# A change to a kernel

A Trainium2 kernel in Tile. Each change is traced through the code before it is run; then its result is given, and at the end why.

## The inputs

From the reference program:

~~~python
D_MODEL = 1024
BATCH = 1
SEQ = 1024
DEPTH = 2
GRID_W = 64
CTX_LEN = 256
N_MIXERS = 2
N_HEADS = 16
N_KV_HEADS = 4
HEAD_DIM = D_MODEL // N_HEADS
GQA_GROUP = N_HEADS // N_KV_HEADS
Q_DIM = N_HEADS * HEAD_DIM
KV_DIM = N_KV_HEADS * HEAD_DIM
ROPE_AXIS_DIM = HEAD_DIM // 2
ROPE_THETA = 10000.0
ATTN_SCALE = HEAD_DIM ** -0.5
Q_BLOCK = 128
FOURIER_GROUPS = 4
N_GROUPS = 4
EXPERTS_PER_GROUP = 8
N_EXPERTS = N_GROUPS * EXPERTS_PER_GROUP
TOP_K_IN_GROUP = 2
D_EXPERT = D_MODEL // 2
MOE_BLOCK = 128
N_ATTN_LAYERS = (DEPTH + N_MIXERS - 1) // N_MIXERS
N_FOURIER_LAYERS = DEPTH // N_MIXERS
EPS = 1e-6
kernel_name = 'hybrid_attn_fourier_hmoe_dit'
_drawn_inputs = setup_inputs
def setup_inputs(seed: int = 0) -> dict:
    key = jax.random.key(seed)
    ks = jax.random.split(key, 21)
    nrm = lambda k, shape, s: jax.random.normal(k, shape, jnp.float32) * s
    return {
        'x': nrm(ks[0], (BATCH, SEQ, D_MODEL), 1.0),
        'c': nrm(ks[1], (BATCH, D_MODEL), 1.0),
        'ctx': nrm(ks[2], (BATCH, CTX_LEN, D_MODEL), 1.0),
        'c_ctx': nrm(ks[3], (D_MODEL,), 1.0),
        'w_mod': nrm(ks[4], (DEPTH, D_MODEL, 6 * D_MODEL), 0.5 * D_MODEL ** -0.5),
        'b_mod': nrm(ks[5], (DEPTH, 6 * D_MODEL), 0.02),
        'norm_mix': 1.0 + nrm(ks[6], (DEPTH, D_MODEL), 0.02),
        'norm_ffn': 1.0 + nrm(ks[7], (DEPTH, D_MODEL), 0.02),
        'attn_w_qkv': nrm(ks[8], (N_ATTN_LAYERS, D_MODEL, Q_DIM + 2 * KV_DIM), D_MODEL ** -0.5),
        'attn_q_norm': 1.0 + nrm(ks[9], (N_ATTN_LAYERS, HEAD_DIM), 0.02),
        'attn_k_norm': 1.0 + nrm(ks[10], (N_ATTN_LAYERS, HEAD_DIM), 0.02),
        'attn_w_o': nrm(ks[11], (N_ATTN_LAYERS, Q_DIM, D_MODEL), Q_DIM ** -0.5),
        'fourier_w_o': nrm(ks[12], (N_FOURIER_LAYERS, D_MODEL, D_MODEL), D_MODEL ** -0.5),
        'moe_w_rg': nrm(ks[13], (DEPTH, D_MODEL, N_GROUPS), D_MODEL ** -0.5),
        'moe_b_rg': nrm(ks[14], (DEPTH, N_GROUPS), 0.01),
        'moe_w_re': nrm(ks[15], (DEPTH, D_MODEL, N_EXPERTS), D_MODEL ** -0.5),
        'moe_b_re': nrm(ks[16], (DEPTH, N_EXPERTS), 0.01),
        'moe_w1': nrm(ks[17], (DEPTH, N_EXPERTS, D_MODEL, D_EXPERT), D_MODEL ** -0.5),
        'moe_w3': nrm(ks[18], (DEPTH, N_EXPERTS, D_MODEL, D_EXPERT), D_MODEL ** -0.5),
        'moe_w2': nrm(ks[19], (DEPTH, N_EXPERTS, D_EXPERT, D_MODEL), D_EXPERT ** -0.5),
        'final_norm': 1.0 + nrm(ks[20], (D_MODEL,), 0.02),
    }
def setup_inputs(seed=0):
    import zlib
    import numpy as np
    out = dict(_drawn_inputs(seed))
    spreads = {}
    factors = {'ctx': 5.332,
     'norm_mix': 7.958,
     'norm_ffn': 3.563,
     'attn_q_norm': 8.0,
     'attn_k_norm': 8.0,
     'moe_b_rg': 6.341,
     'moe_b_re': 6.064,
     'final_norm': 2.953}
    for name, (base, spread) in spreads.items():
        noise = np.random.default_rng([zlib.crc32(name.encode()), seed]).standard_normal(out[name].shape)
        drawn = base * np.exp(spread * noise) if base else spread * noise
        out[name] = __import__('jax').numpy.asarray(drawn.astype(out[name].dtype))
    for name, factor in factors.items():
        out[name] = (out[name] * factor).astype(out[name].dtype)
    return out
~~~

## The kernel

This version passes the check below. Parts that the changes do not touch are left out, as marked.

~~~python
import math
from contextlib import ExitStack, contextmanager, nullcontext
import numpy as np
import concourse.bass as bass
import concourse.tile as tile
from concourse import mybir
from concourse.masks import make_identity
from concourse._compat import with_exitstack
F32 = mybir.dt.float32
F32R = mybir.dt.float32r
BF = mybir.dt.bfloat16
I32 = mybir.dt.int32
AF = mybir.ActivationFunctionType
OP = mybir.AluOpType
# ... lines 15 to 17 left out
P = 128
D = 1024
# ... lines 20 to 31 left out
DE = 512
EPS = 1e-6
CAP = 104
# ... lines 35 to 64 left out
    r = []
    for _ in range(2):
        b = v.astype(np.float32).view(np.uint32).astype(np.uint64)
        b = (b + 0x7FF + ((b >> 12) & 1)) & 0xFFFFF000
        r.append(b.astype(np.uint32).view(np.float32))
        v = v - r[-1]
    return r
def host_tables():
    f = np.float32
    half = 16
    inv = (f(10000.0) ** (-np.arange(half, dtype=f) / f(half))).astype(f)
    t = token_order()
    ar = (t // 64).astype(f)[:, None] * inv
    ac = (t % 64).astype(f)[:, None] * inv
    rc = np.concatenate([np.cos(ar), np.cos(ar), np.cos(ac), np.cos(ac)], 1).astype(f)
    rs = np.concatenate([-np.sin(ar), np.sin(ar), -np.sin(ac), np.sin(ac)], 1).astype(f)
    n = np.arange(512)
    ang = 2.0 * np.pi * ((n[:, None] * n[None, :]) % 1024) / 1024.0
    pc, ps = np.cos(ang) / 512.0, np.sin(ang) / 512.0
    sgn = 1.0 - 2.0 * (n % 2)
    c0 = ((sgn - 1.0) / 512.0)[None]
    m = np.arange(P)
    an2 = 2.0 * np.pi * ((m[:, None] * (m[None, :] + 1)) % 256) / 256.0
    cc, cs = np.cos(an2), np.sin(an2)
    cc[:, 127] *= 0.5
    ce = np.zeros((36, 4, P))
    ci = np.zeros((36, 4))
    ca = np.zeros((P, 4, 4))
    for i in range(4):
        ce[i, i] = ce[32 + i, i] = -sgn[:P] * np.where(m == 127, 0.5, 1.0)
        ci[i, i] = ci[32 + i, i] = 1.0
        ca[:, i, i] = 1.0
    alt = np.zeros((P, 2))
    alt[:, 0] = -sgn[:P] / 512.0
    r = {"rope_c": rc, "rope_s": rs, "dft_c0": c0, "dft_ce": ce, "dft_ci": ci, "dft_ca": ca, "dft_alt": alt,
         "dft_msk": (m[:, None] > 0)}
    r["dft_pc"] = pc
    for k, v in (("ps", ps), ("cc", cc), ("cs", cs)):
        r[f"dft_{k}h"], r[f"dft_{k}l"] = two_parts(v)
    return {k: v.astype(f) for k, v in r.items()}
class Ctx:
    def pool(self, st, name, bufs, side=None, psum=False):
        kw = {"space": PSUM} if psum else {}
        if side:
            kw["side"] = side
        return st.enter_context(self.tc.tile_pool(name=name, bufs=bufs, reuse_waits="tile", **kw))
@contextmanager
def behind(g, ins, engine=mybir.EngineType.SP):
    cur = g.nc.cur_bb.bb.instructions
    last = cur[-1]
    yield
    for i in cur[next(k for k in range(len(cur) - 1, -1, -1) if cur[k] is last) + 1:]:
        if i.engine == engine:
            g.tc.add_manual_dep(i, ins.name, mybir.DependencyInfo(mybir.DependencyClass.Sync, mybir.DependencyReason.DATA),
                                reason="behind")
def rsqrt(g, pool, dst, src, scale, shape, tag, pw=False):
    nc = g.nc
    v, a = (pool.tile([P] + shape[1:], F32, name=tag + x)[:shape[0]] for x in "va")
    nc.vector.tensor_scalar(v, src, scale, EPS, OP.mult, OP.add)
    if pw:
        g.pow = nc.gpsimd.tensor_tensor(dst, v, g.mhalf.to_broadcast(shape), OP.pow).ins
    else:
        nc.scalar.activation(a, v, AF.Sqrt)
        nc.vector.reciprocal(dst, a)
# ... lines 129 to 135 stand in the diff
class Place:
    def __init__(self, get, rows=False):
        self.get, self.rows = get, rows
    def tile(self, shape, dt, name):
        return self.get()
def set_raws(g, more=()):
    g.raws = list(more) + [g.raw] * 2
def load_piece(g, src, k, eng=None, order="(k p) n -> p k n"):
    t = raw_tile(g)
    eng = eng or g.nc.sync
    src = src.rearrange(order, p=P)
    ts = t if isinstance(t, list) else [t]
    k //= len(ts)
    for i, v in enumerate(ts):
        g.piece = eng.dma_start(v.rearrange("p (k n) -> p k n", k=k), src[:, k * i:k * i + k]).ins
    return t
def split_piece(g, t, hp, dst=None, lo_eng=None):
    nc = g.nc
    if dst is None:
        h, l = hp.tile([P, 2048], F32R, name="wh"), hp.tile([P, 2048], F32R, name="wl")
    else:
        h, l = dst[:, 0], dst[:, 1]
    nc.scalar.copy(h, t)
    (lo_eng or nc.vector).tensor_sub(l, t, h)
    return h, l
def mm3(nc, out, lh, ll, wh, wl, start, stop):
    nc.tensor.matmul(out, lh, wh, start=start, stop=False)
    nc.tensor.matmul(out, lh, wl, start=False, stop=False)
    nc.tensor.matmul(out, ll, wh, start=False, stop=stop)
def adaln_setup(g):
    nc = g.nc
    with g.tc.tile_pool(name="ada0", bufs=1) as p, g.tc.tile_pool(name="ada0p", bufs=1, space=PSUM) as pp:
        c16 = p.tile([16, P], F32, name="c16")
        nc.sync.dma_start(c16[0:8], g.a["c"].rearrange("o (k p) -> (o k) p", p=P))
        nc.sync.dma_start(c16[8:16], g.a["c_ctx"].rearrange("(k p) -> k p", p=P))
        pt = pp.tile([P, 16], F32, name="pt")
        nc.tensor.transpose(pt, c16, g.ident[:16, :16])
        nc.vector.memset(g.scol, 0.0)
        nc.scalar.activation(g.scol[:, :, 0:2].rearrange("p k c -> p c k"), pt.rearrange("p (c k) -> p c k", c=2), AF.Silu)
def adaln_group(g, l, gi, pp, wk, conds=1, tag=None, after=False):
    nc = g.nc
    box = {}
    def piece(k):
        if k == 0:
            box["ps"] = pp.tile([P, 512], F32, name="adap")
            b = g.a["b_mod"][l:l + 1, 2048 * gi:2048 * gi + 2048]
            for c in range(conds):
                nc.sync.dma_start(g.bm[c:128:32], b.rearrange("o (j n) -> (o j) n", j=4))
        ps = box["ps"]
        src = g.a["w_mod"][l, k * P:(k + 1) * P, 2048 * gi:2048 * gi + 2048]
        if after and k < 3:
            with g.tc.issue_after(g.qs_load.ins):
                w = load_piece(g, src, 1)
        else:
            w = load_piece(g, src, 1)
        for j in range(4):
            nc.tensor.matmul(ps[32 * j:32 * j + 32], g.scol[:, k], w[:, 512 * j:512 * j + 512],
                             start=(k == 0), stop=(k == KD - 1))
    def fin():
        row = wk.tile([P, 512], F32, name="adar", tag=tag or "adar")
        nc.vector.tensor_add(row, box["ps"], g.bm)
        return row
    return [lambda k=k: piece(k) for k in range(KD)] + [fin]
def adaln_store(g, l, gi, row):
    g.nc.sync.dma_start(g.mod[l][0:1, 2048 * gi:2048 * gi + 2048].rearrange("o (j n) -> (o j) n", j=4), row[0:128:32])
def bcast_row(g, dst, src_row, eng=None):
    n = src_row.shape[1]
    (eng or g.nc.gpsimd).dma_start(dst, bass.AP(tensor=src_row.tensor, offset=src_row.offset, ap=[[0, P], [1, n]]))
def load_x(g, dst, t, eng=None):
    nc = g.nc
    if t < 4:
        (eng or nc.sync).dma_start(dst, g.a["x"][0, t * P:(t + 1) * P])
    else:
        nc.gpsimd.indirect_dma_start(out=dst, out_offset=None, in_=g.a["x"].rearrange("b s d -> (b s) d"),
                                     in_offset=bass.IndirectOffsetOnAxis(ap=g.rev[:, t - 4:t - 3], axis=0))
def row_stats(g, pool, x, dst, tag, junk=None, n=P, pw=False):
# ... lines 212 to 215 left out
    g.act = nc.scalar.activation(junk, x, AF.Square, accum_out=ss).ins
    rsqrt(g, pool, dst, ss, 1.0 / D, [n, 1], tag, pw)
def phase_qkv(g):
# ... lines 219 to 224 left out
    with ExitStack() as st:
        hp = g.pool(st, "qkw", 2)
        one = g.pool(st, "qk1", 1)
        w0 = g.Xp.tile([P, 2, 2, 2048], F32, name="X")
# ... lines 229 to 233 left out
        sub = ExitStack()
        wk = g.pool(sub, "qk", 2)
        order = list(range(NT, NTA)) + list(range(NT))
        xs = {}
        def s0(t):
# ... lines 239 to 243 left out
            rs = wk.tile([P, 1], F32, name="rs")
            row_stats(g, wk, x, rs, "st")
            nc.vector.tensor_scalar(x, x, rs, None, OP.mult)
            xs[t] = x
        nm8 = one.tile([8, P], F32, name="nm8")
# ... lines 249 to 263 left out
        gain = one.tile([P, 2, 2, HD], F32, name="gain")
        T = one.tile([P, 2, 2, NT, HD], F32, name="T")
        for b in early:
            g.raws.remove(b)
        w0 = g.Xp.tile([P, 2, 2, 2048], F32R, name="X")
# ... lines 269 to 281 left out
        modT = one.tile([P, 16, 2], F32, name="modT")
# ... lines 283 to 289 left out
        nmc = one.tile([P, KD], F32, name="nmc")
        nc.vector.tensor_copy(nmc, ptn[:, 0, :8])
        Ac = one.tile([P, 2, KD], F32, name="Ac")
        for c in range(2):
            nc.vector.scalar_tensor_tensor(Ac[:, c], modT[:, 8:16, c], 1.0, nmc, OP.add, OP.mult)
# ... lines 295 to 308 left out
        def s1(t):
            lat = t < NT
            c = 0 if lat else 1
            if t not in xs:
                s0(t)
            x = xs.pop(t)
# ... lines 315 to 333 left out
        def s2(t, W, fill):
# ... lines 335 to 338 left out
            nc.scalar.copy(g.V[:, t], kv[:, 256:512])
# ... lines 340 to 342 left out
            nc.scalar.copy(kcat[:, :, 0], kf)
            nc.scalar.copy(kcat[:, :, 1], kf)
            nc.vector.tensor_sub(kcat[:, :, 2], kf, kcat[:, :, 0])
            ks[t] = kcat
        def s3(t):
            kcat = ks.pop(t)
            def hi():
# ... lines 350 to 352 left out
                nc.scalar.copy(g.KS[:, :, t * P:(t + 1) * P], pk)
# ... lines 354 to 361 left out
        for i, t in enumerate(order):
# ... lines 363 to 368 left out
            if i == WQ_AT:
                with tc.issue_after(g.sq):
# ... lines 371 to 373 left out
        sub.close()
        wk = g.pool(st, "qk2", 2)
# ... lines 376 to 383 left out
        def q2(t, nb, fill):
# ... lines 385 to 389 left out
            with tc.issue_after(g.sq):
                finish()
            def parts():
                qcat = cat.tile([P, 8, 2, HD], F32R, name="cat")
                nc.scalar.copy(qcat[:, :, 0], qf)
                nc.vector.tensor_sub(qcat[:, :, 1], qf, qcat[:, :, 0])
                qs_[t, nb] = qcat
            todo.append(parts)
# ... lines 398 to 401 left out
        def q3(t, nb):
            qcat = qs_.pop((t, nb))
            qs = wk.tile([P, 8, P], F32R, name="qst", bufs=1)
            def part(u):
# ... lines 406 to 409 left out
                nc.scalar.copy(qs[:, hs], pq)
# ... lines 411 to 443 left out
def smax_steps(g, u, qs, wk, pp, tag, tagt, bufs=None):
# ... lines 445 to 466 left out
    def fin():
        mc = box["mc"]
        for h in range(2):
# ... lines 470 to 472 left out
            nc.scalar.copy(qm[64:66, h], pt[:2])
    todo += [negate, fin]
    return qm, todo
def norm_rope(g, wk, ps, nh, out, T, gain):
# ... lines 477 to 480 left out
    g.sq = nc.scalar.activation(sq, src, AF.Square).ins
    ss = wk.tile([P, nh], F32, name=tag + "ss")
    nc.vector.reduce_sum(ss, sq, axis=AX.X)
    rs = wk.tile([P, nh], F32, name=tag + "rs")
    rsqrt(g, wk, rs, ss, 1.0 / HD, [P, nh], tag)
    rb = rs[:, :, None].to_broadcast([P, nh, HD])
# ... lines 487 to 501 left out
def phase_attn(g):
    nc, tc, a = g.nc, g.tc, g.a
    with ExitStack() as st:
        pp = g.pool(st, "atP", 2)
        wk = g.pool(st, "at", 2)
# ... lines 507 to 522 left out
        def main(u, fill):
# ... lines 524 to 596 left out
            nc.scalar.copy(ou, po)
# ... lines 598 to 601 left out
            def total():
# ... lines 603 to 607 left out
                nc.scalar.copy(su, ps)
# ... lines 609 to 614 left out
        for l, gi in ((0, 1), (0, 2), (1, 0), (1, 1), (1, 2)):
            steps = adaln_group(g, l, gi, po_, wk, after=not ada)
# ... lines 617 to 620 left out
        for i, u in enumerate(units):
            queries(i + 2)
            f1 = smax(i + 1) if i + 1 < len(units) else []
            if i == 6:
                with tc.issue_after(g.qs_load.ins):
# ... lines 626 to 636 left out
        wl = W[k // 2][1].rearrange("p (k n) -> p k n", k=2)[:, k % 2, ns]
        mm3(nc, ps, oh[:, k], ol[:, k], wh, wl, k == 0, k == KD - 1)
def fold_steps(g, pool):
# ... lines 640 to 649 left out
    def combine(q, n):
        r = box[q, n]
        ws = [pool.tile([P, 512], F32, name=f"fs{i}") for i in range(2)]
        for w, op in zip(ws, (OP.add, OP.subtract)):
# ... lines 654 to 656 left out
    def part(q, n, i):
        w = box[q, n][i]
        h = pool.tile([P, 512], F32R, name="fh", bufs=1)
        nc.scalar.copy(h, w)
# ... lines 661 to 689 left out
def phase_wo(g):
    nc, tc, a = g.nc, g.tc, g.a
    mo = Moe(g, 0)
    mo.begin()
    with ExitStack() as st:
# ... lines 695 to 698 left out
        with ExitStack() as sw:
            wk = g.pool(sw, "wo", 2)
            one = g.pool(sw, "wo1", 1)
            hp = g.pool(sw, "wow", 2)
            pm = g.pool(sw, "wom", 2, psum=True)
            G1 = one.tile([P, D], F32, name="G1")
            bcast_row(g, G1, g.mod[0][0:1, 2 * D:3 * D], nc.sync)
            def split(t):
# ... lines 707 to 709 left out
                g.act = nc.scalar.copy(oh, o).ins
# ... lines 711 to 718 left out
            fold = fold_steps(g, g.pool(sf, "fold", 2, side="right"))
            xs = {}
            def fetch(t):
                xs[t] = wk.tile([P, D], F32, name="x")
                load_x(g, xs[t], t, nc.scalar)
# ... lines 724 to 727 left out
            for t in range(NT):
                oh, ol = O.pop(t)
                x = xs.pop(t)
# ... lines 731 to 737 left out
                def folds(p):
                    for _ in range(min(FOLDS[t][p], len(fold))):
                        with tc.issue_after(g.act):
                            fold.pop(0)()
# ... lines 742 to 780 left out
        with tc.issue_after(g.lt):
# ... lines 782 to 784 left out
def route_setup(g, mo, one, wk):
    nc, a, l = g.nc, g.a, mo.l
    r = Ctx()
    r.A2 = one.tile([P, D], F32, name="A2")
    r.B2 = one.tile([P, D], F32, name="B2")
# ... lines 790 to 794 left out
    def gain():
        nc.vector.scalar_tensor_tensor(nf, r.A2, 1.0, nf, OP.add, OP.mult)
        nc.scalar.copy(r.A2.rearrange("t (q j p) -> t q j p", q=2, j=4), nf.rearrange("t (q p j) -> t q j p", q=2, j=4))
    r.gain = gain
    r.W = one.tile([P, KD, 64], F32, name="Wr")
# ... lines 800 to 804 left out
    r.bias = one.tile([P, NG + NE], F32, name="br")
    bcast_row(g, r.bias[:, :NG], a["moe_b_rg"][l:l + 1])
    bcast_row(g, r.bias[:, NG:], a["moe_b_re"][l:l + 1])
    r.H, r.X, r.l = mo.H, mo.X, mo.l
    r.u, r.hT, r.rs, r.order, r.rsp = {}, {}, {}, [], one
# ... lines 810 to 818 left out
def route_stats(g, r, t, x1, wk, junk):
    r.rs[t] = r.rsp.tile([P, 1], F32, name=f"rs{t}")
    row_stats(g, wk, x1, r.rs[t], "rst", junk, pw=t == POW_TILE)
    g.nc.sync.dma_start(r.X[t * P:(t + 1) * P], x1)
def transposed(g, h, hT, pt_, act=False):
    nc = g.nc
    for q in range(2):
# ... lines 826 to 828 left out
        i = (nc.scalar.copy if q or act else nc.vector.tensor_copy)(hT[:, 4 * q:4 * q + 4], pt)
    g.act = i.ins
def route_transpose(g, r, t, wk, pt_):
# ... lines 832 to 837 left out
    r.h = nc.vector.scalar_tensor_tensor(u, u, r.rs[t], r.B2, OP.mult, OP.add).ins
    r.last = (nc.sync if r.l or t < NT - 1 else nc.scalar).dma_start(r.H[t * P:(t + 1) * P], u).ins
    r.order.append(t)
def logits(g, r, hT, n, wk, pt_):
# ... lines 842 to 847 left out
    g.act = g.lt = nc.scalar.copy(lt, pl).ins
# ... lines 849 to 852 left out
def route_logits(g, r, b, wk, pt_):
    p = logits(g, r, r.hT.pop(b), 2, wk, pt_)
    for i in range(2):
        g.nc.vector.scalar_tensor_tensor(g.LG[:, 2 * b + i], p[:, i], r.rs[r.order[2 * b + i]], r.bias, OP.mult, OP.add)
# ... lines 857 to 860 left out
def route_begin(g, m, l):
# ... lines 862 to 864 left out
    m.posm = m.one.tile(sh, F32, name="posm")
    m.posb = m.one.tile(sh, BF, name="posb")
    m.OHb = m.one.tile(sh, BF, name="OHb")
    m.val = m.one.tile([P, NT, NE, 5], BF, name="val")
    m.extra = m.one.tile([P, 1], I32, name="extra")
    m.te = m.one.tile([P, 2, NX], F32, name="te")
    nc.gpsimd.tensor_scalar(m.val[:, :, :, 0], g.thi[l][:, :, None].to_broadcast(sh), 1.0, None, OP.mult)
    nc.gpsimd.tensor_scalar(m.val[:, :, :, 1], g.pcol[:, None, :].to_broadcast(sh), 1.0, None, OP.mult)
def route_part(g, m, n0, n1, buf=None, pt_=None):
# ... lines 874 to 876 left out
    with ExitStack() as st:
# ... lines 878 to 880 left out
        V = nc.vector
# ... lines 882 to 908 left out
        V.scalar_tensor_tensor(les, oh1, -3.0e38, le, OP.mult, OP.add)
# ... lines 910 to 926 left out
        V.scalar_tensor_tensor(m.posm[:, ns], pre, 1.0, m.OHb[:, ns], OP.add, OP.mult)
        V.tensor_copy(m.posb[:, ns], m.posm[:, ns])
        ex = T("ex", N, NG)
        V.tensor_tensor(ex, lg[:, :, 0], gm.to_broadcast([P, N, NG]), OP.subtract)
# ... lines 931 to 938 left out
        o1, o2 = (oh.rearrange("p t g e -> p t (g e)") for oh in (oh1, oh2))
# ... lines 940 to 943 left out
        V.tensor_scalar(w1, e2, 1.0, None, OP.add)
# ... lines 945 to 950 left out
        V.tensor_mul(o1, o1, w1[:, :, None].to_broadcast(sh))
        V.tensor_mul(o2, o2, w2[:, :, None].to_broadcast(sh))
        G = o1
        V.tensor_add(G, o1, o2)
# ... lines 955 to 958 left out
        if n1 == NT:
            m.cnt = m.one.tile([P, NE], F32, name="cnt")
            V.tensor_copy(m.cnt, cnt)
def route_extra(g, m, t):
    V = g.nc.vector
# ... lines 964 to 972 left out
    for s_ in (1, 2, 4, 8, 16):
        V.tensor_copy(oth[:, :s_], cur[:, :s_])
        V.tensor_add(oth[:, s_:], cur[:, s_:], cur[:, :NE - s_])
# ... lines 976 to 983 left out
    V.tensor_scalar(m.te[:, 1], m.te[:, 1], float(CAP), float(CAP), OP.mult, OP.add)
def slot_index(g, m, wk, pp, n, posm, val, tag):
# ... lines 986 to 998 left out
    nc.vector.tensor_scalar(row, pi[:, :, 1], float(SEQ), None, OP.add)
    idx = wk.tile([CAP, n], I32, name="idx" + tag, bufs=b)
    g.idx = nc.vector.tensor_add(idx, row, pi[:, :, 0]).ins
# ... lines 1002 to 1004 left out
class Moe:
    def __init__(self, g, l):
        self.g, self.l = g, l
        self.H, self.X = g.Hs[l], g.Xs[l]
# ... lines 1009 to 1020 left out
        self.wk = self.g.pool(st, "mo", bufs)
# ... lines 1022 to 1026 left out
    def quarter(self, t, i):
# ... lines 1028 to 1030 left out
        nc.scalar.copy(h, t)
# ... lines 1032 to 1036 left out
        if pool:
            self.sub = i.ins
        else:
            self.vsub = i.ins
        return h, l
    def finish_late(self):
        for l, t, h in self.late:
            self.vsub = self.g.nc.vector.tensor_sub(l, t, h).ins
        self.late = []
        self.feed()
    def place(self, get, rows=False):
        self.g.raws.insert(0, Place(get, rows))
# ... lines 1049 to 1053 left out
    def resume(self, ins):
        self.limit = len(self.order)
        with behind(self.g, ins):
            self.feed()
    def begin_weights(self, r, last=None):
        self.limit = min(self.limit, NHELD)
        with behind(self.g, r.h) if last else self.g.tc.issue_after(r.last):
# ... lines 1061 to 1069 left out
                del self.raw[i]
            self.ns += 1
            self.feed()
    def get(self, n):
        self.split(n + AHEAD)
        return self.sp.pop(n)
    def load(self, which, e, i, eng=None):
        src = self.w[which][e]
        n = src.shape[-2] // 2
        src = src[..., i * n:(i + 1) * n, :]
        if len(src.shape) == 3:
            src = src.rearrange("o r n -> (o r) n")
        t = load_piece(self.g, src, n // P, eng, "(p k) n -> p k n")
        self.piece = self.g.piece
        return t
    def gather(self, xg, idx, src=None):
        self.last = self.g.nc.gpsimd.indirect_dma_start(out=xg, out_offset=None, in_=self.H if src is None else src,
                                            in_offset=bass.IndirectOffsetOnAxis(ap=idx, axis=0),
                                            bounds_check=SEQ - 1, oob_is_err=False)
    def xin(self, xg):
        g, nc = self.g, self.g.nc
        xh = self.wk.tile([P, KD, CAP], F32R, name="xh")
        xl = self.wk.tile([P, KD, CAP], F32R, name="xl")
        for q in range(2):
            pt = self.ps.tile([P, 4, CAP], F32, name="pt", bufs=2)
            for j in range(4):
                nc.tensor.transpose(pt[:, j], xg[:, (4 * q + j) * P:(4 * q + j + 1) * P], g.ident[:CAP, :CAP])
            nc.scalar.copy(xh[:, 4 * q:4 * q + 4], pt)
            nc.vector.tensor_sub(xl[:, 4 * q:4 * q + 4], pt, xh[:, 4 * q:4 * q + 4])
        return xh, xl
    def psum(self, name, bufs=1):
        return self.ps.tile([CAP, 512], F32, name=name, bufs=bufs)
    def mm(self, out, x, piece, i, n=0, kpp=2):
        hv, lv = (t.rearrange("p (k n) -> p k n", k=kpp)[:, :, n * 512:(n + 1) * 512] for t in piece)
        for j in range(kpp):
            k = i * kpp + j
            mm3(self.g.nc, out, x[0][:, k], x[1][:, k], hv[:, j], lv[:, j], k == 0, k == 4 * kpp - 1)
    def hidden(self, h1, h3):
        nc = self.g.nc
        s_ = self.wk.tile([CAP, DE], F32, name="s", bufs=1)
        h1, h3 = (h.rearrange("t (i p j) -> t i j p", i=2, j=2) for h in (h1, h3))
        sv = s_.rearrange("t (i j p) -> t i j p", i=2, j=2)
        nc.scalar.activation(sv, h1, AF.Silu)
        gg = self.wk.tile([P, DE], F32, name="gg", bufs=1)[:CAP]
        nc.vector.tensor_mul(gg.rearrange("t (i j p) -> t i j p", i=2, j=2), sv, h3)
        return gg
    def gT(self, gg):
        nc = self.g.nc
        pt = self.ps.tile([P, 4, CAP], F32, name="pt", bufs=2)
        for j in range(4):
            nc.tensor.transpose(pt[:, j], gg[:, j * P:(j + 1) * P], self.g.ident[:CAP, :CAP])
        gh = self.wk.tile([P, 4, CAP], F32R, name="gh")
        gl = self.wk.tile([P, 4, CAP], F32R, name="gl")
        nc.scalar.copy(gh, pt)
        nc.vector.tensor_sub(gl, pt, gh)
        return gh, gl
    def store(self, py, idx, gate):
        nc = self.g.nc
        y = self.wk.tile([CAP, D], F32, name="y")
        for n in range(2):
            ns = slice(n * 512, (n + 1) * 512)
            nc.vector.scalar_tensor_tensor(y[:, ns], py[n], gate, self.G2[:CAP, ns], OP.mult, OP.mult)
        return y, lambda: nc.gpsimd.indirect_dma_start(
            out=self.X, out_offset=bass.IndirectOffsetOnAxis(ap=idx, axis=0), in_=y, in_offset=None,
# ... lines 1134 to 1140 stand in the diff
            bcast_row(self.g, self.G2, self.g.mod[self.l][0:1, 5 * D:6 * D], self.g.nc.sync)
    def next_norm(self):
        g, nc = self.g, self.g.nc
        if self.l:
            with g.tc.issue_after(self.piece):
                bcast_row(g, self.V, g.a["final_norm"].rearrange("(o d) -> o d", o=1), nc.sync)
            return
        bcast_row(g, self.G2, g.a["norm_mix"][1:2], nc.sync)
        bcast_row(g, self.V, g.mod[1][0:1, D:2 * D], nc.sync)
        nc.vector.scalar_tensor_tensor(self.V, self.V, 1.0, self.G2, OP.add, OP.mult)
        self.tab = {}
    def table(self, n):
        with self.g.tc.issue_after(self.piece):
            self.tab[n] = dft_table(self.g, self.vec, n)
    def begin(self):
        self.st = ExitStack()
        self.m = Ctx()
        self.m.one = self.g.one
    def open_vectors(self, side=None):
        self.vst = ExitStack()
        vec = self.vec = self.g.pool(self.vst, "vec", 1, side=side)
        self.G2, self.V = (vec.tile([P, D], F32, name=n) for n in ("G2", "V"))
    def open_weights(self, side=None):
        g = self.g
        self.hp = g.pool(self.st, "mow", NSP, side=side)
        g.raws[:0] = [Place(lambda n=n: g.wowA.tile([P, 2048], F32, name=n)) for n in ("wh", "wl", "wh", "wl")]
        self.use(NRAW[self.l])
    def use(self, n):
        self.nraw += n
        self.feed()
def phase_moe(g, mo, after=None, fin=None):
    nc, tc = g.nc, g.tc
    m = mo.m
    info = {}
    with mo.st as st:
        mo.pools(st, 2)
        xgs = [mo.wk.tile([CAP, D], F32, name="xg", bufs=GA) for i in range(GA)]
        nc.gpsimd.memset(xgs[0], 0.0)
        def prep(b, n=IB):
            idx, gate = slot_index(g, m, mo.wk, mo.ps, n, lambda e: m.posb[:, :, b + e], lambda e, t: m.val[:, t, b + e], str(n))
            for e in range(n):
                info[b + e] = idx[:, e:e + 1], gate[:, e:e + 1]
        def gather(e):
            if e < NE:
                mo.gather(xgs[e % GA], info[e][0])
        prep(0, 1)
        gather(0)
        first = mo.last.ins
        with tc.issue_after(first):
            free = nc.gpsimd.memset(mo.wk.tile([P, 1], F32, name="behind", bufs=1), 0.0).ins
            for t in xgs[1:]:
                nc.gpsimd.memset(t, 0.0)
        with behind(g, free, mybir.EngineType.DVE):
            mo.finish_late()
            prep(1, 3)
        mo.resume(first)
        for e in range(1, GA):
            gather(e)
        X = {0: mo.xin(xgs[0])}
        gather(GA)
        k = 0
        prev = None
        for e in range(NE + 1):
            if e == DROP1[0]:
                mo.drop(DROP1[1][mo.l], lambda b: b.rows)
# ... lines 1206 to 1227 left out
            if late:
                late_st = mo.store(py, *info[e - 1])
                with tc.issue_after(mo.sub):
                    late_st[1]()
            if e < NE:
# ... lines 1233 to 1237 left out
                if e == 0:
                    with tc.issue_after(mo.vsub):
                        prep(IB)
                gather(e + 1 + GA)
            def third():
                nonlocal k
                h3 = mo.psum("h3")
                for i in range(4):
                    mo.mm(h3, X[e], mo.get(k + i), i)
                    if e and i == 1 and not early and not late:
                        with tc.issue_after(mo.vsub):
# ... lines 1249 to 1278 left out
            elif e:
                y, add = st_[0]
                if fin and e == NE:
                    xr = xgs[e % GA]
                    nc.vector.tensor_add(xr, xr, y)
                    fin.rows(mo.wk, xr, info[e - 1][0])
                if 1 < e < NE:
                    with tc.issue_after(mo.sub):
                        add()
                else:
                    add()
    if not fin:
        state = after()
    with ExitStack() as st:
        mo.pools(st, 1)
        wk = mo.wk
        mo.hp = g.pool(st, "mow", 2)
# ... lines 1296 to 1301 left out
        with tc.For_i(0, nx, 1):
            nc.vector.tensor_scalar(it, it, 1.0, None, OP.add)
# ... lines 1304 to 1318 left out
            nc.vector.tensor_scalar(pb, pq, ef[:, 1:2], None, OP.subtract)
# ... lines 1320 to 1345 left out
            if fin:
                mo.gather(xg, idx, mo.X)
                fin.rows(wk, xg, idx)
# ... lines 1349 to 1353 left out
def dft_table(g, pool, name, tag=None, eng=None):
# ... lines 1355 to 1358 left out
    g.table = (eng or g.nc.sync).dma_start(t.bitcast(F32), src).ins
    return t
class Fourier:
    order = [0, 4, 1, 5, 2, 6, 3, 7]
    def __init__(self, g, mo):
        nc = g.nc
        self.g = g
        self.st, self.sA, self.sC = ExitStack(), ExitStack(), ExitStack()
        fp = g.pool(self.st, "foF", 1)
        self.FE = fp.tile([68, 512], F32R, name="FE")
        self.F5 = [fp.tile([P, 4, 2], F32R, name=f"F5{w}") for w in range(2)]
        self.F5E = fp.tile([68, 2], F32R, name="F5E")
        fa = self.fa = g.pool(self.sA, "foA", 1, side="right")
        self.pc = dft_table(g, g.raw, "pc", "raw").bitcast(F32)
        g.tc.add_manual_dep(g.table, mo.vsub.name,
                            mybir.DependencyInfo(mybir.DependencyClass.Sync, mybir.DependencyReason.DATA),
                            reason="behind the rows' sums")
        t = mo.tab
        self.cc, self.cs, self.ce, self.ci, self.ca, self.alt, self.c0 = (
            (t["cch"], t["ccl"]), (t["csh"], t["csl"]), t["ce"], t["ci"], t["ca"], t["alt"].bitcast(F32), t["c0"])
        self.e0 = fa.tile([1, 512], F32R, name="e0")
        self.B1 = fa.tile([1, D], F32, name="B1")
        nc.sync.dma_start(self.B1, g.mod[1][0:1, 0:D])
        self.ue = fa.tile([36, 512], F32R, name="ue")
        self.u5e = fa.tile([36, 2], F32R, name="u5e")
        self.zero = fa.tile([P, 16], F32R, name="zero")
        for t in (self.FE, self.F5E, self.ue, self.u5e, self.zero, self.e0):
            nc.gpsimd.memset(t.bitcast(F32), 0.0)
        nc.gpsimd.memset(self.e0[0:1, 0:1].bitcast(F32), 2.0)
    def run(self, mo):
        g, nc, a = self.g, self.g.nc, self.g.a
        sW, sV = ExitStack(), mo.vst
        self.combine(mo)
        mo = Moe(g, 1)
        mo.begin()
        self.transform(sW)
        sV.close()
        route_begin(g, mo.m, 1)
        self.project(sW, mo)
        return mo
    def combine(self, mo):
        g, nc = self.g, self.g.nc
        pc, c0, e0, alt, zero, A1 = self.pc, self.c0, self.e0, self.alt, self.zero, mo.V
        OQ = self.OQ = [g.wowA.tile([P, 4, 512], F32R, name="wh") for _ in range(2)]
        self.pu = g.pool(self.sA, "fou", 6, psum=True)
        self.pe = g.pool(self.sA, "foe", 1, psum=True)
        U = self.U = [self.pu.tile([P, 512], F32, name="u") for _ in range(4)]
        UE = self.UE = self.pe.tile([4, 512], F32, name="ue")
        U5 = self.U5 = self.pe.tile([P, 16], F32, name="u5")
        W = g.pool(self.st, "foP", 1)
        self.WP = [W.tile([P, 4, D], F32R, name=f"WP{w}") for w in range(2)]
        with self.sC as sC:
            one = g.pool(sC, "foC", 1)
            wk = g.pool(sC, "fo", 2)
            def fold(dst, src, op, copy):
                v = src.rearrange("p (g c) -> p g c", g=4)
                g.last_fold = nc.vector.tensor_tensor(dst[:, :, 1:128], v[:, :, 1:128], v[:, :, 255:128:-1], op).ins
                if op == OP.add:
                    copy(dst[:, :, 0:129:128], v[:, :, 0:129:128])
            def parts_of(f, pool, name):
                h, lo = (pool.tile(list(f.shape), F32R, name=name + w) for w in "hl")
                nc.scalar.copy(h, f)
                nc.vector.tensor_sub(lo, f, h)
                return h, lo
# ... lines 1423 to 1438 stand in the diff
                    u = one.tile([P, D], F32, name=f"u{s_}")
                    nc.vector.tensor_mul(u, g.X[:, i + 4 * s_], A1)
# ... lines 1441 to 1451 stand in the diff
                nc.tensor.matmul(UE, b[0:1, :, 128], rhs, start=start, stop=False)
            def parts(i):
                r0, r1, add, dif = xs[i]
                nc.scalar.activation(add[0], add[0], AF.Copy, scale=r0)
                ef = wk.tile([P, 4, 129], F32, name="ef")
                ief = nc.vector.scalar_tensor_tensor(ef, add[1], r1, add[0], OP.mult, OP.add).ins
                last = i == 3
                for q in range(4):
                    nc.tensor.matmul(U[q], ef[:, q, 0:P], pc[:, i], start=False, stop=last)
                nc.tensor.matmul(UE, ef[:, :, 128], pc[:, i], start=False, stop=last)
                if i == 0:
                    nc.tensor.matmul(U5, ef[:, 0, 0:P], zero.bitcast(F32), start=True, stop=False)
                nc.tensor.matmul(U5[0:4, 8:10], ef[:, :, 128], alt, start=False, stop=False)
# ... lines 1465 to 1474 stand in the diff
                        nc.scalar.activation(bf, add[1][0:1], AF.Copy, scale=r1[0:1])
# ... lines 1476 to 1493 stand in the diff
                nc.sync.dma_start(self.WP[w].bitcast(F32), g.Wf[0, w].rearrange("q p n -> p q n"))
    def transform(self, sW):
        g, nc, a = self.g, self.g.nc, self.g.a
        pu, pe_, U, UE, U5, ps_ = self.pu, self.pe, self.U, self.UE, self.U5, self.ps
        FE, F5, F5E, OQ, cc, cs, ce, ca, ci = (self.FE, self.F5, self.F5E, self.OQ, self.cc, self.cs,
                                                   self.ce, self.ca, self.ci)
        ue, u5e, zero = self.ue, self.u5e, self.zero
        W = g.pool(sW, "foW", 1)
        FP = self.FP = [W.tile([P, 4, 512], F32R, name=f"FP{w}") for w in range(2)]
        WQ = W.tile([P, 4, D], F32R, name="WQ")
        WE = self.WE = W.tile([68, D], F32R, name="WE")
        nc.gpsimd.memset(WE.bitcast(F32), 0.0)
        for j, k in ((0, 0), (32, 1), (64, 0)):
            nc.sync.dma_start(WE[j:j + 4].bitcast(F32), g.We[k])
        nc.sync.dma_start(WQ.bitcast(F32), g.Wf[1, 0].rearrange("q p n -> p q n"))
        with self.sA, ExitStack() as sU:
            wk = g.pool(sU, "fU", 2)
            uw = [g.raw.tile([P, 4, 512], F32R, name="raw") for _ in range(2)]
            def split(ps, d=None):
                if d is None:
                    t = g.atq.tile([P, 2, 512], F32R, name="qs")
                    d = t[:, 0], t[:, 1]
                h, lo = d
                nc.scalar.copy(h, ps)
                nc.vector.tensor_sub(lo, ps, h)
                return h, lo
            def stack(t, ps, n):
                nc.scalar.copy(t[0:4], ps)
                if n == 3:
                    nc.scalar.copy(t[32:36], ps)
                nc.vector.tensor_sub(t[32 * n - 32:32 * n - 28], ps, t[0:4])
            def rows(q):
                u = pu.tile([P, 512], F32, name="u")
                qs = slice(q * P, q * P + P)
                for i in range(4):
                    mm3(nc, u, OQ[0][:, i, qs], OQ[1][:, i, qs], ps_[0][:, i], ps_[1][:, i], i == 0, i == 3)
                return u
            def even(q):
                f = pu.tile([P, 512], F32, name="u")
                mm3(nc, f, cc[0], cc[1], *us[q], True, False)
                nc.tensor.matmul(f, ce[:, q], ue, start=False, stop=True)
                nc.scalar.copy(FP[0][:, q], f)
                nc.vector.tensor_sub(FP[1][:, q], f, FP[0][:, q])
                for w in range(2):
                    nc.tensor.matmul(fe, ca[:, q], us[q][w], start=(q == 0 and w == 0), stop=False)
            us = [split(U[q], (uw[0][:, q], uw[1][:, q])) for q in range(4)]
            O = [rows(0), rows(1)]
            stack(ue, UE, 2)
            u5 = split(U5[:, 0:8], [wk.tile([P, 8], F32R, name=f"u5{w}") for w in "hl"])
            stack(u5e, U5[0:4, 8:10], 2)
            fe = pe_.tile([4, 512], F32, name="ue")
            even(0)
            O.append(rows(2))
            even(1)
            O.append(rows(3))
            wl = [g.wowA.tile([P, 2, D], F32R, name="wl") for _ in range(2)]
            for i, t in enumerate(wl):
                nc.sync.dma_start(t.bitcast(F32), g.Wf[1, 1, 2 * i:2 * i + 2].rearrange("q p n -> p q n"))
            self.WQ = [[WQ[:, q] for q in range(4)], [wl[q // 2][:, q % 2] for q in range(4)]]
            ous = [split(O[0])]
            even(2)
            ous.append(split(O[1]))
            even(3)
            nc.tensor.matmul(fe, ci, ue, start=False, stop=True)
            stack(FE, fe, 3)
            f5 = pe_.tile([P, 16], F32, name="u5")
# ... lines 1560 to 1567 left out
            for q in range(4):
# ... lines 1569 to 1572 left out
                nc.scalar.copy(OQ[0][:, q], f)
                nc.vector.tensor_sub(OQ[1][:, q], f, OQ[0][:, q])
            nc.scalar.copy(F5[0].rearrange("p g c -> p (g c)"), f5[:, 0:8])
            nc.vector.tensor_sub(F5[1].rearrange("p g c -> p (g c)"), f5[:, 0:8], F5[0].rearrange("p g c -> p (g c)"))
            stack(F5E, f5[0:4, 8:10], 3)
    def project(self, sW, mo):
        g, nc, a = self.g, self.g.nc, self.g.a
        FP, FE, F5, F5E, OQ, WP, WQ, WE = self.FP, self.FE, self.F5, self.F5E, self.OQ, self.WP, self.WQ, self.WE
        with ExitStack() as st:
# ... lines 1582 to 1586 left out
            with sW:
                one = g.pool(sW, "fw1", 3)
                pm = g.pool(sW, "fwm", 4, psum=True)
                msk = one.tile([P, 1], F32, name="msk", bufs=1)
# ... lines 1591 to 1593 left out
                def product(i, between):
                    ts = slice(i * P, i * P + P)
                    x0, x1 = g.X[:, i], g.X[:, i + 4]
                    for n in range(2):
# ... lines 1598 to 1602 left out
                        ye = one.tile([P, 512], F32, name="ye")
                        if i:
                            nc.scalar.copy(ye, ps)
# ... lines 1606 to 1611 left out
                    for n in range(2):
                        ns = slice(n * 512, n * 512 + 512)
                        ps = pm.tile([P, 512], F32, name="mm")
                        for q in range(4):
# ... lines 1616 to 1619 left out
                            mm3(nc, ps, OQ[0][:, q, ts], OQ[1][:, q, ts], WQ[0][q][:, ns], WQ[1][q][:, ns], q == 0, q == 3)
                        yo = one.tile([P, 512], F32, name="yo")
                        nc.scalar.copy(yo, ps)
                        if i:
                            nc.vector.tensor_add(x0[:, ns], x0[:, ns], ps)
                        else:
                            nc.vector.scalar_tensor_tensor(x0[:, ns], ps, msk, x0[:, ns], OP.mult, OP.add)
# ... lines 1627 to 1629 left out
                    for t in (i, i + 4):
                        route_stats(g, r, t, g.X[:, t], rwk, one.tile([P, 512], F32, name="ye").bitcast(BF))
# ... lines 1632 to 1636 left out
                for i in range(4):
# ... lines 1638 to 1641 left out
                    if i == 2:
                        route_part(g, mo.m, *ROUTE_F[0], one.tile([P, 512], F32, name="yo"), pt_)
# ... lines 1644 to 1650 left out
            with g.tc.issue_after(g.lt):
                mo.split(NSP - 1)
            route_part(g, mo.m, *ROUTE_F[1])
def store_rows(g, dst, src, t):
    nc = g.nc
    if t < 4:
        return nc.sync.dma_start(dst[t * P:(t + 1) * P], src)
    return nc.gpsimd.indirect_dma_start(out=dst, out_offset=bass.IndirectOffsetOnAxis(ap=g.rev[:, t - 4:t - 3], axis=0),
                                        in_=src, in_offset=None)
class Final:
    def __init__(self, g, mo, out):
        self.g, self.mo, self.out = g, mo, out
    def norm(self, wk, x, n=P):
        g = self.g
        rs = wk.tile([P, 1], F32, name="frs")[:n]
        t = raw_tile(g)
        t = t[0] if isinstance(t, list) else t
        row_stats(g, wk, x, rs, "fst", t[:n, :D // 2].bitcast(BF), n)
        g.nc.vector.scalar_tensor_tensor(x, x, rs, self.mo.V[:n], OP.mult, OP.mult)
    def load(self):
        self.xs = {t: self.mo.load_back(t) for t in ORDER}
    def tiles(self, wk):
        g = self.g
        xs = self.xs
        n = 2
        for t0 in range(0, NT, n):
            ss = wk.tile([P, n], F32, name="ftss")
            for i, t in enumerate(ORDER[t0:t0 + n]):
                junk = raw_tile(g)
                junk = (junk[0] if isinstance(junk, list) else junk)[:, :D // 2].bitcast(BF)
                g.nc.scalar.activation(junk, xs[t], AF.Square, accum_out=ss[:, i:i + 1])
            rs = wk.tile([P, n], F32, name="ftrs")
            rsqrt(g, wk, rs, ss, 1.0 / D, [P, n], "ft")
            for i, t in enumerate(ORDER[t0:t0 + n]):
                x = xs[t]
                g.nc.vector.scalar_tensor_tensor(x, x, rs[:, i:i + 1], self.mo.V, OP.mult, OP.mult)
                d = store_rows(g, self.out, x, t).ins
                g.tc.declare_no_dep(d, group="rows", reason="different rows")
                g.tc.add_to_no_dep_group("rows", d)
    def rows(self, wk, x, idx):
        g, V = self.g, self.g.nc.vector
        self.norm(wk, x, CAP)
        r, a, b = (wk.tile([CAP, 1], F32, name=f"fr{i}") for i in range(3))
        V.tensor_copy(r, idx)
        V.tensor_scalar(a, r, -2.0, 1536.0, OP.mult, OP.add)
        V.tensor_scalar(b, r, 512.0, None, OP.is_gt)
        V.tensor_mul(a, a, b)
        V.scalar_tensor_tensor(a, r, 1024.0, a, OP.is_lt, OP.mult)
        ix = wk.tile([CAP, 1], I32, name="frx")
        V.tensor_add(ix, r, a)
        g.nc.gpsimd.indirect_dma_start(out=self.out, out_offset=bass.IndirectOffsetOnAxis(ap=ix, axis=0), in_=x,
                                       in_offset=None, bounds_check=SEQ - 1, oob_is_err=False)
def consts(g, const):
    nc = g.nc
    with g.tc.tile_pool(name="const0", bufs=1) as tmp:
        def iota(name, shape, pattern, base, mult, dt=F32, pool=const):
            t = pool.tile(shape, dt, name=name)
            nc.gpsimd.iota(t, pattern=pattern, base=base, channel_multiplier=mult, allow_small_or_imprecise_dtypes=True)
# ... lines 1709 to 1723 left out
        nc.vector.tensor_scalar(r2, rf, 1023.5, -512.0, OP.is_gt, OP.mult)
# ... lines 1725 to 1733 left out
def kernel_body(ctx: ExitStack, tc: tile.TileContext, a, out):
# ... lines 1735 to 1772 left out
        g.X = g.Xp.tile([P, NT, D], F32, name="X")
        g.wowA = g.pool(ctx, "wowA", 2, side="right")
# ... lines 1775 to 1777 left out
    g.one = g.pool(ctx, "mo1", 1)
    mo = phase_wo(g)
    fo = phase_moe(g, mo, lambda: Fourier(g, mo))
    mo = fo.run(mo)
    phase_moe(g, mo, fin=Final(g, mo, out))
# ... lines 1783 to 1800 left out
~~~

## The check

Each version is built for the chip and then run in the instruction-level simulator with its race detector on. The run must end, and the outputs must be finite and agree with the reference within bounds. A version can fail by a data race, a semaphore race, a deadlock, NaN or inf, wrong values, a read of memory that it has not written, or a refusal by the build. The simulator fills memory that was never written with NaN and refuses most reads of bytes that still belong to an earlier tile. Tile gives a tile its slot at its first write; tiles of one tag take their slots in the order in which the code first writes them, while other ready work may be reordered; a deadlock over slots is found when the kernel is built. The race detector takes semaphore waits and drains, with what follows from them, as order. Queue order serves between TensorE's matmuls and transposes, except in the row-tile case below; on another engine it does not order a compute instruction's write after an earlier compute instruction's read, whatever the distance. It also counts as data races, when nothing orders them, two engines on one PSUM bank and 32-partition quadrant, reads included; two matmuls from different row tiles of one tiling mode into one bank and quadrant; and two Pool instructions in which different Q7 cores both read or both write the same 16 partitions, the cores being counted from each operand's start partition. A wait on an engine's compute instruction covers its earlier compute instructions. Most reads of SBUF or PSUM bytes last written under another tensor's name are refused, padding included.

## Change 1, to the kernel above

~~~diff
--- before.py
+++ after.py
@@ -129,7 +129,7 @@
     nc.vector.tensor_mul(a, dst, dst)
     nc.vector.tensor_mul(a, a, v)
     nc.vector.tensor_scalar(a, a, -0.5, 1.5, OP.mult, OP.add)
-    nc.vector.tensor_mul(dst, dst, a)
+    g.rsqrt = nc.vector.tensor_mul(dst, dst, a).ins
 def raw_tile(g):
     g.raws.append(g.raws.pop(0))
     return g.raws[-1].tile([P, 2048], F32, name="raw")
@@ -1134,7 +1134,9 @@
             bounds_check=SEQ - 1, oob_is_err=False, compute_op=OP.add)
     def load_back(self, t):
         g = self.g
-        self.back = g.nc.sync.dma_start(g.X[:, t], self.X[t * P:(t + 1) * P]).ins
+        i = (g.nc.scalar if t == 4 else g.nc.sync).dma_start(g.X[:, t], self.X[t * P:(t + 1) * P]).ins
+        if t != 4:
+            self.back = i
         return g.X[:, t]
     def vectors(self):
         with self.g.tc.issue_after(self.piece):
@@ -1423,16 +1425,17 @@
             bs = one.tile([1, 4, 129], F32, name="bs")
             fold(bs, self.B1, OP.add, nc.vector.tensor_copy)
             bs = parts_of(bs, one, "bs")
-            sub = [one.tile([P, 4, 128], F32, name=f"sub{j}") for j in range(4)]
+            sub = [one.tile([P, 4, 128], F32, name=f"sub{j}") for j in range(8)]
+            nc.scalar.activation(one.tile([1, 4], F32, name="root"), self.e0[0:1, 0:4].bitcast(F32), AF.Sqrt)
             for v in sub:
                 nc.gpsimd.memset(v[:, :, 0:1], 0.0)
             xs = {}
             def rows(i, after=None):
                 ss = wk.tile([P, 2], F32, name="frss")
                 for s_ in range(2):
-                    x = mo.load_back(i + 4 * s_)
+                    x = g.X[:, i + 4 * s_]
                     nc.scalar.activation(one.tile([P, D], BF, name="junk"), x, AF.Square, accum_out=ss[:, s_:s_ + 1])
-                rs = wk.tile([P, 2], F32, name="frs")
+                rs = one.tile([P, 2], F32, name=f"frs{i}")
                 rsqrt(g, wk, rs, ss, 1.0 / D, [P, 2], "fst")
                 f = []
                 for s_ in range(2):
@@ -1441,11 +1444,11 @@
                     add = wk.tile([P, 4, 129], F32, name=f"add{s_}")
                     with g.tc.issue_after(after[0]) if after and s_ else nullcontext():
                         fold(add, u, OP.add, nc.scalar.copy)
-                    fold(sub[2 * (i % 2) + s_], u, OP.subtract, None)
+                    fold(sub[2 * i + s_], u, OP.subtract, None)
                     f.append(add)
                 if i == 0:
                     self.first = g.last_fold
-                xs[i] = rs[:, 0:1], rs[:, 1:2], f, sub[2 * (i % 2):][:2]
+                xs[i] = rs[:, 0:1], rs[:, 1:2], f, sub[2 * i:][:2]
             def row_products(b, rhs, start=False):
                 for q in range(4):
                     nc.tensor.matmul(U[q], b[0:1, q, 0:P], rhs, start=start, stop=False)
@@ -1465,10 +1468,6 @@
                 for q in range(4):
                     nc.tensor.matmul(U5[:, 2 * q:2 * q + 2], ef[:, q, 0:P], alt, start=False, stop=last and q == 3)
                 after = ief, nc.scalar.activation(dif[0], dif[0], AF.Copy, scale=r0).ins
-                ov, o1 = (v.rearrange("p g c -> p (g c)") for v in dif)
-                nc.vector.scalar_tensor_tensor(ov, o1, r1, ov, OP.mult, OP.subtract)
-                nc.scalar.copy(OQ[0][:, i], ov)
-                nc.vector.tensor_sub(OQ[1][:, i], ov, OQ[0][:, i])
                 if i == 0:
                     bf = one.tile([1, 4, 129], F32, name="bf")
                     with g.tc.issue_after(after[1]):
@@ -1476,18 +1475,31 @@
                         for b in parts_of(bf, one, "b"):
                             row_products(b, c0)
                 return after
+            def odd(i):
+                r0, r1, add, dif = xs[i]
+                ov, o1 = (v.rearrange("p g c -> p (g c)") for v in dif)
+                nc.vector.scalar_tensor_tensor(ov, o1, r1, ov, OP.mult, OP.subtract)
+                nc.scalar.copy(OQ[0][:, i], ov)
+                nc.vector.tensor_sub(OQ[1][:, i], ov, OQ[0][:, i])
+            for i in range(4):
+                for s_ in range(2):
+                    mo.load_back(i + 4 * s_)
             rows(0)
             with g.tc.issue_after(self.first):
                 for w, b in enumerate(bs):
                     row_products(b, e0, w == 0)
+            with g.tc.issue_after(g.rsqrt):
+                rows(1)
             after = parts(0)
-            rows(1, after)
-            with g.tc.issue_after(after[1]):
+            with g.tc.issue_after(after[0]):
                 rows(2)
             parts(1)
             rows(3)
             parts(2)
-            parts(3)
+            after = parts(3)
+            with g.tc.issue_after(after[0]):
+                for i in range(4):
+                    odd(i)
             with g.tc.issue_after(mo.back):
                 self.ps = [dft_table(g, g.wowA, "ps" + w, "wl") for w in "hl"]
             for w in range(2):
~~~

### Trace

1. The diff in order.
 - `rsqrt` tail: the last multiply is recorded as `g.rsqrt`.
 - `load_back`: row block 4 goes to the ACT queue, and `self.back` skips it.
 - `combine`: `sub` grows from 4 to 8 tiles of [P,4,128] F32, and a [1,4] `root` Sqrt on ACT reads `e0`.
 - `rows`: it reads `g.X` directly, `rs` moves from `wk` tag `frs` to `one` tags `frs0..3`, and `sub` is indexed by 2i.
 - `parts`: it loses the odd half, which becomes `odd(i)` and writes `OQ`.
 - Tail: eight loads come first, the order is rows 0, rows 1, parts 0, rows 2, parts 1, rows 3, parts 2, parts 3, then odd 0..3, with new `issue_after` anchors.

2. `g.rsqrt`. Could the anchor be stale or missing? `rows(0)` calls `rsqrt(g, wk, rs, ss, ...)`, whose closing `g.rsqrt = nc.vector.tensor_mul(dst, dst, a).ins` runs for either branch. No other `rsqrt` call is traced between `rows(0)` and the `with`, so the anchor is the multiply of row pair 0 on DVE. Inside the block `rows(1)` reassigns `g.rsqrt`, but the argument has already been evaluated. The edges bind DVE instructions of `rows(1)` behind an earlier DVE instruction that needs only pair 0's data, so no cycle arises.

3. `load_back`. The calls run t = 0, 4, 1, 5, 2, 6, 3, 7. Only t = 4 uses `nc.scalar`; the other seven set `self.back`, so the final value is the t = 7 load on SP. `issue_after(mo.back)` then binds the `dft_table` loads, also on SP by default. Does anything order the loads after the scatter-adds into `self.X`? Those went through DRAM accesses tracked by Tile, in `phase_moe`, which is complete in code order before `fo.run(mo)`. The load on ACT gets the same tracked wait. The Trainium skill's DMA page says that a queue alone does not order a DMA's read after an earlier DMA's write and the completion semaphore does; Tile puts that wait in for a tracked access. In `Final.load` the call returns `g.X[:, t]` as before.

4. Reads of `g.X`. In `rows(i)`, `x = g.X[:, i + 4 * s_]` is read by the ACT Square and by `nc.vector.tensor_mul(u, g.X[:, i + 4 * s_], A1)`. The writers are `load_back(i + 4 * s_)`, traced ahead of `rows(0)`, under the same tile. All indices 0..7 are covered: i = 0 gives 0 and 4, i = 3 gives 3 and 7. The read-after-write wait follows from that shared tile, including for the load on the ACT queue, where the Square is a later instruction of the issuing engine but still depends on the DMA.

5. `root`. The input `self.e0[0:1, 0:4].bitcast(F32)` was filled by `nc.gpsimd.memset(t.bitcast(F32), 0.0)` over the whole tile, then 2.0 in column 0, both in `__init__`. The square roots are finite, the operand is one partition in SBUF, and the output is never read. An unread write to its own `one` tag disturbs nobody. ACT may run Sqrt on fp32.

6. `sub`. Eight tiles, each memset by Pool in column 0. `rows(i)` folds into `sub[2i + s_]`, columns 1 to 127 of each group, so i = 0 uses 0 and 1, i = 2 uses 4 and 5, i = 3 uses 6 and 7. `xs[i]` stores `sub[2 * i:][:2]`, exactly two tiles even at i = 3. All 128 columns are written before `parts(i)` scales `dif[0]`. Pool and DVE touch disjoint columns, and the ACT scale reads both, a tracked dependency.

7. `frs`. `odd(i)` uses `r1` long after other rows have run. Would a two-slot tag overwrite it? The tile is now `frs{i}` in `one`, one tag per i, each allocated once, so rs of pair 0 survives to `odd(0)`. Had it stayed in `wk` with 2 slots, the third allocation would have waited on a late reader; the new names remove that.

8. `wk` slots, `bufs` 2. Tags `add0` and `add1`: rows 0 takes slot 0, rows 1 takes slot 1, rows 2 needs slot 0 back. The readers of the first `add` pair are the ACT scale, `ief`, and at i = 0 the `bf` activation on `add[1][0:1]`, all in `parts(0)`, traced before rows 2. Likewise rows 3 waits on `parts(1)`. The odd half does not read `add` (it unpacks it only), so no late release exists. `ef` rotates in parts order and its readers are matmuls. `frss` ends inside its own `rows`.

9. Single-slot `u0`, `u1`, `junk` in `one`. Rows 1 writes `u0` after rows 0's folds, among them the ACT edge copy `copy(dst[:, :, 0:129:128], ...)`. Could the anchors invert this? Rows 1 is bound to pair 0's rsqrt, which precedes those folds. Rows 2 is bound to `after[0]`, the `ief` of pair 0 on DVE; `ief` needs pair 0's ACT scale, which needs only pair 0's folds. No chain returns to rows 2.

10. `parts` and PSUM. `U[q]` gets `start=True` from `row_products(b, e0, w == 0)`, traced before rows 1 and before `parts(0)`; the matmuls of `parts` into `U[q]` carry `start=False`. Accumulation order and `last = i == 3` stay. `U5` still begins at i = 0. Nothing new touches a PSUM bank, and the Trainium skill's flag rules meet the same sequence of writes.

11. `odd`. For i = 0, `dif[0]` holds fold × r0; `scalar_tensor_tensor(ov, o1, r1, ov, OP.mult, OP.subtract)` gives dif1·r1 − dif0·r0, the same expression as the removed lines. It runs for i = 0..3, so every `OQ[w][:, i]` is filled before `transform` reads them in `rows(q)`. `after = parts(3)` returns the tuple with its `ief`; odd's DVE operations follow it. ACT's copy to `OQ[0]` and DVE's subtraction have tracked waits. The block sits inside `with self.sC`, so `sub` and `frs` are alive. `OQ` tiles are tag `wh` while the tables take `wl`; the delay in first writes crosses no other `wh` allocation.

12. Space. `foC` gains four tiles of 2048 bytes, 8 KiB per partition, plus small `frs` and `root` padding. The total depends on pools in left-out lines and cannot be formed; it stays the residual risk of a refusal.

13. Weighing. The riskiest new access is `odd(i)` reading `r1` and `dif` late, closed by `name=f"frs{i}"` and `sub[2 * i:][:2]`. The ACT load of t = 4 is closed by the tracked tile dependency. No fault was found in order, slots or values; a pass is forecast, with space the unresolved point.

Verdict before the run: it passes the check (chance of passing: 84 in 100).

### Result

The version passed the check. It also gave the right result on a Trainium2 chip.

## Why change 1 passed

A near version deadlocked:

~~~text
DeadlockException: Deadlock detected!
Tile frs_13801 (needed by I-13806, InstReciprocal from kernel.py::128) is waiting for a slot of tag 'frs' (without tag= or offset=, a tile's tag is its name) of pool 'fo' (bufs=2); all of that tag's slots are held by frs_13706, frs_13743.
Tile u5_14048 (needed by I-14049, InstMatmult from kernel.py::1572) is waiting for a slot of tag 'u5' (without tag= or offset=, a tile's tag is its name) of pool 'foe' (bufs=1); all of that tag's slots are held by u5_13656.
[cut]
~~~

From that version to this one:

~~~diff
--- before.py
+++ after.py
@@ -1436,5 +1436,5 @@
                     x = g.X[:, i + 4 * s_]
                     nc.scalar.activation(one.tile([P, D], BF, name="junk"), x, AF.Square, accum_out=ss[:, s_:s_ + 1])
-                rs = wk.tile([P, 2], F32, name="frs")
+                rs = one.tile([P, 2], F32, name=f"frs{i}")
                 rsqrt(g, wk, rs, ss, 1.0 / D, [P, 2], "fst")
                 f = []
~~~

The easiest break is the life of the per-pair statistic `rs`. The change moves the odd half into `odd(i)`, which still reads `r1` from `xs[i]`, traced after `rows(3)` and held by `issue_after(after[0])` behind the `ief` of `parts(3)`. All four `rs` tiles must therefore be alive at once.

The passing version writes `rs = one.tile([P, 2], F32, name=f"frs{i}")`: four tags, `frs0` to `frs3`, each allocated once, so no pair waits for another pair's release.

The near version differs only in `wk.tile([P, 2], F32, name="frs")`, one tag with two slots. Its message says `frs_13801`, needed by an `InstReciprocal`, waits for a slot of tag `frs` in pool `fo` (bufs=2), held by `frs_13706` and `frs_13743`. That instruction fits `nc.vector.reciprocal(dst, a)`, the first write of `rs`. Likely the holders are pairs 0 and 1 and the waiter is pair 2. Pair 0 is freed only after `odd(0)`, `odd(0)` follows `parts(3)`, and `parts(3)` needs pair 3's `rs`, which comes after pair 2's: a cycle.

The waiting `u5` tile is likely a consequence, since the old `u5` is still unfinished. The rule, two slots per tag and a wait for release, is printed in the message.

The trace in hindsight. Step 7 decided it: it asked whether a two-slot tag could hold `r1` for the late `odd(i)`, and `frs{i}` answered. It stopped at "would have waited on a late reader"; the wait is a cycle, as the near version's message shows.

Step 9 is false in "which needs only pair 0's folds": the scale is `AF.Copy, scale=r0`, so it also needs pair 0's `rs`, and `ief` needs `r1`. The conclusion stands, since these too belong to pair 0.

Step 12 left the space open because pool totals rest on left-out lines; its 8 KiB is right (4 × 2048 bytes), and the pass settles that the build fits. The chip run was correct too, which settles the ACT load of block 4 for that run.

To carry over. When a change defers a reader of a rotating tile past later iterations, count how many of that tag's tiles must be alive together, and compare that with its `bufs`, including small statistics such as `rs`.
